# Two-layer transformer trunk with differential and multi-pattern causal attention

A Trainium2 kernel in Tile, and a series of changes to it. Each change is traced through the code, then its result is given.

The kernel runs two layers of projections, differential and multi-pattern attention, gating and a per-layer embedding step for 512 tokens of width 1024. Each fp32 projection operand is split into an `F32R` high half and a low remainder, and `PASSES` multiplies the halves in three matmuls that accumulate in one PSUM bank. The weights that `part` uses pass through `STG`, or `OF[:, 4:6]` for the fourth load, by DMA, are split by `high` on ScalarE and `low` on VectorE or GpSimd into five `RING` slots, and are read by `part` on TensorE. `Plan` gives each TensorE piece a start on a modelled clock, which advances by the piece's length, and puts every other item at the end of the last piece at or before its place, or at `6.0 * t` where there is none, plus its offset. `run` calls everything in that order under `manual_schedule`, and data dependencies follow the order of the calls, so each buffer must be written by an earlier call than the one that reads it.

## The inputs

The reference program's inputs, by name, type and shape:

~~~text
x: float32 [1, 512, 1024]
p: float32 [2, 1, 512, 256]
attn_norm_gain: float32 [2, 1024]
w_in: float32 [2, 1024, 4096]
w_out: float32 [2, 1024, 1024]
lambda_q1: float32 [2, 64]
lambda_k1: float32 [2, 64]
lambda_q2: float32 [2, 64]
lambda_k2: float32 [2, 64]
subln_gain: float32 [2, 128]
ple_norm_gain: float32 [2, 1024]
w_ple_gate: float32 [2, 1024, 1024]
w_ple: float32 [2, 256, 1024]
final_norm_gain: float32 [1024]
~~~

## The kernel

This version passes the check below.

~~~python
import bisect
import math
import numpy as np
import concourse.bass as bass
from concourse import mybir
from concourse.masks import make_identity
F32 = mybir.dt.float32
F32R = mybir.dt.float32r
AF = mybir.ActivationFunctionType
OP = mybir.AluOpType
PSUM = bass.MemoryType.PSUM
DRAM = bass.MemoryType.DRAM
D = 1024
S = 512
DEPTH = 2
HD = 64
PLE = 256
T = S // 128
KB = D // 128
ROPE_THETA = 500000.0
ROPE_DIM = 16
NEG = -1.0e30
EPS = 1e-6
SUB_EPS = 1e-5
QOFF = [0, 128, 384, 768]
UNITS = 48
def const_tables():
    half = ROPE_DIM // 2
    inv = np.power(np.float32(ROPE_THETA),
                   -np.arange(half, dtype=np.float32) * np.float32(2.0 / ROPE_DIM)).astype(np.float32)
    ang = (np.arange(S, dtype=np.float32)[:, None] * inv[None, :]).astype(np.float32)
    cos, sin = np.cos(ang).T, np.sin(ang).T
    c = np.ones((128, S), np.float32)
    s = np.zeros((128, S), np.float32)
    for h in (0, 64):
        c[h:h + half] = cos
        c[h + half:h + ROPE_DIM] = cos
        s[h:h + half] = -sin
        s[h + half:h + ROPE_DIM] = sin
    r = np.arange(128)[:, None]
    k = np.arange(512)[None, :]
    dist = 384 + r - k
    mult = (((dist >= 0) & (dist <= 128)).astype(np.int64) + ((dist >= 0) & (dist % 4 == 0))
            + ((dist >= 0) & (dist % 16 == 0)))
    ma = np.where(mult > 0, 8.0 * np.log(np.maximum(mult, 1)), NEG).astype(np.float32)
    md = np.where(dist >= 0, 0.0, NEG).astype(np.float32)
    return np.ascontiguousarray(np.stack([c, s, ma, md], axis=1))
class Plan:
    def __init__(self):
        self.pieces, self.items = [], []
    def pe(self, t, us, f, *a):
        self.pieces.append((t, len(self.pieces), us, f, a))
    def at(self, t, us, f, *a):
        self.items.append((t, us, f, a))
    def run(self):
        clock, places, times, todo = 0.0, [], [], []
        for t, n, us, f, a in sorted(self.pieces, key=lambda x: x[:2]):
            todo.append((clock, 0, n, f, a))
            places.append(t)
            clock += us
            times.append(clock)
        for n, (t, us, f, a) in enumerate(self.items):
            i = bisect.bisect_right(places, t)
            todo.append(((times[i - 1] if i else 6.0 * t) + us, 1, n, f, a))
        for _, _, _, f, a in sorted(todo, key=lambda x: x[:3]):
            f(*a)
SEQ = ["vd", "d0", "d1", "va", "a0", "a1", "gd", "ga", "o0", "o1", "p0", "p1"]
QD = [7.6, 8.6, 9.6, 10.6, 11.6, 12.6, 13.6, 14.6]
QA = [19.6, 20.6, 21.6, 22.6, 23.6, 24.6, 25.6, 26.6]
LT, LP, LO = 1.5, 2.15, 1.1
PASSES = ((0, 0), (0, 1), (1, 0))
TO = [0, 512, 896, 1152]
def trunk(tc, x, p, attn_gain, w_in, w_out, lq1, lk1, lq2, lk2, subln, ple_gain, w_gate, w_ple,
          final_gain, tables, out):
    nc = tc.nc
    x2 = x.rearrange("b s d -> (b s) d")
    out2 = out.rearrange("b s d -> (b s) d")
    ACT, DVE, POOL, mm = nc.scalar, nc.vector, nc.gpsimd, nc.tensor.matmul
    with tc.tile_pool(name="sb", bufs=1) as sb, tc.tile_pool(name="ps", bufs=1, space=PSUM) as psp, \
            tc.tile_pool(name="dr", bufs=1, space=DRAM) as drp:
        XY = [sb.tile([128, 16 * 512], F32R, name=f"xy{i}") for i in range(2)]
        NPAIR = 5
        RING = sb.tile([128, NPAIR, 2, 2, 512], F32R, name="ring")
        NSTG = 3
        STG = sb.tile([128, NSTG, 2, 512], F32, name="stg")
        QK = sb.tile([128, 2, 5, 512], F32R, name="qk")
        NT = sb.tile([128, 3, 512], F32R, name="nt")
        FR = sb.tile([128, 12 * 512], F32, name="fr")
        PT = sb.tile([128, 2, 1280], F32R, name="pt")
        OF = sb.tile([128, 8, 512], F32, name="of")
        MISC = sb.tile([128, 3, 512], F32, name="misc")
        CT = sb.tile([128, 4, 512], F32, name="ct")
        IDT = sb.tile([128, 128], F32, name="idt")
        ST = sb.tile([128, 192], F32, name="st")
        hsave = drp.tile([S, D], F32, name="hsave")
        BANK = [psp.tile([128, 512], F32, name=f"b{i}") for i in range(8)]
        C, SN, MA, MD = (CT[:, i, :] for i in range(4))
        NHALF = ST[:, 0:4]
        LAM = [ST[:, 4 + l:5 + l] for l in range(DEPTH)]
        GSUB = [ST[:, 8 + l:9 + l] for l in range(DEPTH)]
        SS = ST[:, 16:32]
        RS = ST[:, 32:36]
        VAR = ST[:, 36:40]
        DST = ST[:, 40:56]
        HST = ST[:, 64:128]
        GROW = MISC[0:1, 1:3, :].rearrange("p a n -> p (a n)")
        FRB = FR.rearrange("p (b n) -> p b n", n=512)
        def H(t, h):
            return FRB[:, 2 * t + h, :]
        def HT(t):
            return FR[:, 1024 * t:1024 * (t + 1)]
        def XN(t, h):
            return FRB[:, 8 + 2 * (t % 2) + h, :]
        PB = [FR[:, 1280 * i:1280 * (i + 1)] for i in range(3)]
        RT = [[FR[:, 3840 + 1024 * i + 512 * j:3840 + 1024 * i + 512 * (j + 1)] for j in range(2)]
              for i in range(2)]
        def UT(reg, lo, kb):
            return XY[reg][:, (8 * lo + kb) * 512:(8 * lo + kb + 1) * 512]
        def UT4(reg, lo, k0, t):
            v = XY[reg][:, (8 * lo + k0) * 512:(8 * lo + k0 + 4) * 512]
            return v.rearrange("p (k n) -> p k n", n=512)[:, :, t * 128:(t + 1) * 128]
        def VD(reg, j):
            return XY[reg][:, j * 1024:(j + 1) * 1024].rearrange("p (h s d) -> p h s d", h=4, s=2)
        def VA(reg, j):
            return XY[reg][:, 4096 + j * 1024:4096 + (j + 1) * 1024].rearrange(
                "p (h s d) -> p h s d", h=8, s=2)
        GN = [OF[:, 2 * i:2 * i + 2, :].rearrange("p a n -> p (a n)") for i in range(2)]
        PTF = OF[:, 4:6, :]
        TH = [OF[:, 6 + i, :] for i in range(2)]
        PLT = [PT[:, i, 0:1024].rearrange("p (k n) -> p k n", k=2) for i in range(2)]
        plan = Plan()
        at, pe = plan.at, plan.pe
        nbank = [0]
        NWARM = 11
        def bank():
            nbank[0] += 1
            return BANK[2 + (nbank[0] - 1) % 6]
        def move(dst, src):
            nc.sync.dma_start(dst.bitcast(F32), src.bitcast(F32))
        loads = []
        def add_pair(t, us, src, hi, lo, eng):
            loads.append((t, us, src, hi, lo, eng))
        def stage(n):
            return OF[:, 4:6, :] if n == NSTG else STG[:, (n - (n > NSTG)) % NSTG]
        def emit_loads():
            order = sorted(range(len(loads)), key=lambda i: loads[i][:2])
            for n, i in enumerate(order):
                t, us, src, hi, lo, eng = loads[i]
                st = stage(n)
                def load(st=st, src=src):
                    nc.sync.dma_start(st, src)
                def high(st=st, hi=hi):
                    ACT.activation(hi, st, AF.Copy)
                def low(k, st=st, hi=hi, lo=lo, eng=eng):
                    eng[k].tensor_sub(lo[:, k], st[:, k], hi[:, k])
                if n <= NSTG:
                    at(-10, 55.0 + 0.1 * n, load)
                else:
                    prev = loads[order[n - NSTG - (n < 2 * NSTG + 1)]]
                    at(prev[0], prev[1] + 3.5, load)
                at(t, us, high)
                for k in range(2):
                    at(t, us + 1.0 + 0.5 * k, low, k)
        npair = [0]
        def chunk(s0, src, k0=0):
            slots = {}
            for r in range(4):
                slot = npair[0] % NPAIR
                npair[0] += 1
                row = (r + k0 // 2) % 4
                slots[row] = slot
                if s0 == 0:
                    t, us = -10, 64.7 + 1.4 * r
                    eng = [DVE, POOL]
                else:
                    t, us = (s0 - 1.5, 0.0) if r == 0 else (s0 - 1 + 0.25 * r, 0.1)
                    eng = [POOL, POOL] if r < 3 else [DVE, POOL]
                add_pair(t, us, src[row], RING[:, slot, 0], RING[:, slot, 1], eng)
            def w(lo, kb):
                return RING[:, slots[kb // 2], lo, kb % 2, :]
            return w
        nunit = [0]
        def unit(s, w, ureg, kind, idx, done, k0=0):
            o = BANK[nunit[0] % 2]
            nunit[0] += 1
            def part(i):
                kb = (i + k0) % KB
                for n, (ul, wl) in enumerate(PASSES):
                    if kind == "tok":
                        a, b = UT(ureg, ul, kb)[:, idx * 128:(idx + 1) * 128], w(wl, kb)
                    else:
                        a, b = w(wl, kb)[:, idx * 128:(idx + 1) * 128], UT(ureg, ul, kb)
                    mm(o, a, b, start=(i == 0 and n == 0), stop=(i == KB - 1 and n == 2))
            for i in range(KB):
                pe(s + i / 8, 0.648, part, i)
            done(s + 0.99, o)
        def sumsq(t, h, eng=ACT):
            acc = SS[:, 2 * t + h:2 * t + h + 1]
            if eng is ACT:
                ACT.activation(XN(t, h), H(t, h), AF.Square, scale=1.0 / 32, accum_out=acc)
            else:
                DVE.tensor_tensor_reduce(XN(t, h), H(t, h), H(t, h), scale=1.0 / D, scalar=0.0,
                                         op0=OP.mult, op1=OP.add, accum_out=acc)
        def rstd(t):
            DVE.tensor_scalar(VAR[:, t:t + 1], SS[:, 2 * t:2 * t + 1], SS[:, 2 * t + 1:2 * t + 2],
                              EPS, op0=OP.add, op1=OP.add)
            POOL.tensor_tensor(RS[:, t:t + 1], VAR[:, t:t + 1], NHALF[:, 0:1], op=OP.pow)
        def xn(t, h, gain):
            DVE.scalar_tensor_tensor(XN(t, h), H(t, h), RS[:, t:t + 1],
                                     gain[:, 512 * h:512 * (h + 1)], op0=OP.mult, op1=OP.mult)
        def norm_T(t0, us0, tt, t, gain, reg):
            at(t0, us0, rstd, t)
            for h in range(2):
                at(t0, us0 + 1.0 + 0.7 * h, xn, t, h, gain)
                b = {}
                def tr(h=h, b=b):
                    b[0] = bank()
                    for k in range(4):
                        nc.tensor.transpose(b[0][:, k * 128:(k + 1) * 128],
                                            XN(t, h)[:, k * 128:(k + 1) * 128], IDT)
                def hi(h=h, b=b):
                    ACT.activation(UT4(reg, 0, 4 * h, t), b[0].rearrange("p (k n) -> p k n", n=128), AF.Copy)
                def lo(h=h, b=b):
                    DVE.tensor_sub(UT4(reg, 1, 4 * h, t), b[0].rearrange("p (k n) -> p k n", n=128),
                                   UT4(reg, 0, 4 * h, t))
                pe(tt + 0.13 * h, 0.436, tr)
                at(tt + 0.13 * h, 0.1, hi)
                at(tt + 0.13 * h, 0.65, lo)
        def load_gain(i, src):
            nc.sync.dma_start(GN[i], src.partition_broadcast(128))
        def setup():
            DVE.memset(PT[:, 0, 0:512].bitcast(F32), 0.0)
            DVE.memset(NHALF, -0.5)
            ACT.activation(ST[:, 132:136], NHALF, AF.Exp)
            make_identity(nc, IDT)
        def load_x(t, h=None):
            cols = slice(0, D) if h is None else slice(512 * h, 512 * h + 512)
            nc.sync.dma_start(HT(t)[:, cols], x2[t * 128:(t + 1) * 128, cols])
        def load_first_gain():
            nc.sync.dma_start(GROW, attn_gain[0].unsqueeze(0))
        def first_gain():
            POOL.partition_broadcast(GN[0], GROW)
        def warm_up():
            b = bank()
            for i in range(NWARM):
                mm(b, PT[:, 0, 0:128], PT[:, 0, 0:512], start=(i == 0), stop=(i == NWARM - 1))
        def load_tables(i):
            nc.sync.dma_start(CT[:, 2 * i:2 * i + 2, :], tables[:, 2 * i:2 * i + 2, :])
        LR = MISC[:, 0, :].rearrange("p (l a d) -> p l a d", l=DEPTH, a=4)
        def load_lambdas():
            for l in range(DEPTH):
                for a, v in enumerate((lq1, lk1, lq2, lk2)):
                    nc.sync.dma_start(LR[:, l, a, :], v[l].partition_broadcast(128))
                nc.sync.dma_start(GSUB[l], subln[l].rearrange("(p o) -> p o", o=1))
        def lambdas():
            tmp = ST[:, 128:132]
            for l in range(DEPTH):
                for c in range(2):
                    DVE.tensor_tensor_reduce(MISC[:, 1, 0:64], LR[:, l, 2 * c], LR[:, l, 2 * c + 1],
                                             scale=1.0, scalar=0.0, op0=OP.mult, op1=OP.add,
                                             accum_out=tmp[:, 2 * l + c:2 * l + c + 1])
            ACT.activation(tmp, tmp, AF.Exp)
            for l in range(DEPTH):
                li = 0.8 - 0.6 * math.exp(-0.3 * l)
                DVE.scalar_tensor_tensor(LAM[l], tmp[:, 2 * l + 1:2 * l + 2], -li,
                                         tmp[:, 2 * l:2 * l + 1], op0=OP.add, op1=OP.subtract)
                DVE.tensor_scalar(GSUB[l], GSUB[l], 0.5 * (1.0 - li), None, op0=OP.mult)
        def st(us, f, *a):
            at(-10, 60 + us, f, *a)
        st(-9, setup)
        st(-8, load_x, 0, 0)
        st(-7, load_x, 0, 1)
        st(-6, load_first_gain)
        for t in range(1, T):
            st(-4 + 0.5 * t, load_x, t)
        at(0, 0.5, load_tables, 0)
        at(0, 0.6, load_tables, 1)
        at(0, 0.7, load_lambdas)
        at(3.5, 0, lambdas)
        st(2.0, first_gain)
        pe(-3, 6.0, warm_up)
        pe(-0.05, 1.2, lambda: None)
        for h in range(2):
            st(2.0 + 0.6 * h, sumsq, 0, h, (ACT, DVE)[h])
        norm_T(-10, 63.2, -0.9, 0, GN[0], 0)
        for t in range(1, T):
            for h in range(2):
                at(t - 1, 0.1 * h, sumsq, t, h, (ACT, DVE)[h])
            norm_T(t - 1, 1.0, t - 0.3, t, GN[0], 0)
        nP = [0]
        nst = [0]
        def softmax_rows(b, pr, e, mask):
            r = {}
            buf = QK[:, pr % 2]
            q, k1, k2 = buf[:, e], buf[:, 2 + e], buf[:, 4]
            a = slice(64 * e, 64 * e + 64)
            def qk(i):
                if i == 0:
                    r["P"] = PB[nP[0] % 3]
                    nP[0] += 1
                    s = HST[:, 16 * (nst[0] % 4):16 * (nst[0] % 4) + 16]
                    nst[0] += 1
                    r["m"], r["d"], r["r"] = (s[:, 4 * j:4 * j + 4] for j in range(3))
                if i in (0, 2, 3):
                    r["b"] = bank()
                o = r["b"][:, 128:384] if i == 1 else r["b"][:, 0:(i + 1) * 128]
                r[i] = o
                n = (i + 1) * 128
                mm(o, q[:, i * 128:(i + 1) * 128], k1[:, 0:n], start=True, stop=False)
                mm(o, q[a, i * 128:(i + 1) * 128], k2[a, 0:n], start=False, stop=True)
            def pq(i):
                return r["P"][:, QOFF[i]:QOFF[i] + (i + 1) * 128]
            def mx(i):
                DVE.tensor_tensor_reduce(pq(i), r[i], mask[:, 512 - (i + 1) * 128:], scale=-0.125,
                                         scalar=3.0e38, op0=OP.add, op1=OP.min,
                                         accum_out=r["m"][:, i:i + 1])
            def ex(i):
                ACT.activation(pq(i), pq(i), AF.Exp, bias=r["m"][:, i:i + 1], scale=-1.0,
                               accum_out=r["d"][:, i:i + 1])
            def rec():
                DVE.reciprocal(r["r"], r["d"])
            for i in range(4):
                pe(b + (0.0, 0.01, 0.13, 0.26)[i], (0.11, 0.22, 0.33, 0.43)[i], qk, i)
                at(b + (0.01, 0.01, 0.13, 0.26)[i], 0.1 + 0.05 * i, mx, i)
                at(b + 0.26, (0.3, 0.7, 1.2, 1.8)[i], ex, i)
            at(b + 0.26, 2.6, rec)
            r["pq"] = pq
            return r
        def transposed(tb, r):
            bk = {}
            W, O = [512, 384, 384], [0, 512, 896]
            def tr(g):
                bk[g] = bank()
                c = 0
                for j in ((0,), (1,), (2, 3))[g]:
                    for i in range(j, 4):
                        nc.tensor.transpose(bk[g][:, c:c + 128], r["pq"](i)[:, j * 128:(j + 1) * 128], IDT)
                        c += 128
            def hi(g):
                ACT.activation(PT[:, 0, O[g]:O[g] + W[g]], bk[g][:, :W[g]], AF.Copy)
            def lo(g):
                DVE.tensor_sub(PT[:, 1, O[g]:O[g] + W[g]], bk[g][:, :W[g]], PT[:, 0, O[g]:O[g] + W[g]])
            for g in range(3):
                pe(tb + 0.13 * g, (0.436, 0.327, 0.327)[g], tr, g)
                at(tb + 0.13 * g, 0.1, hi, g)
                at(tb + 0.13 * g, 0.65, lo, g)
        def head_a(l, B, pr, e, vreg):
            b = B + QA[2 * pr + e]
            r = softmax_rows(b, pr, e, MA)
            def norm(i):
                DVE.tensor_scalar(r["pq"](i), r["pq"](i), r["r"][:, i:i + 1], 0.5, op0=OP.mult, op1=OP.mult)
            for i in range(4):
                at(b + 0.26, 2.7 + 0.25 * i, norm, i)
            transposed(b + LT, r)
            o = {}
            def pv(j):
                if j == 0:
                    o[0] = bank()
                v = VA(vreg, j)[:, 2 * pr + e].rearrange("p s d -> p (s d)")
                for lo in range(2):
                    mm(o[0][:, j * 128:], v, PT[:, lo, TO[j]:TO[j] + 512 - j * 128],
                       start=(j == 0 and lo == 0), stop=(j == 3 and lo == 1))
            def ev1():
                ACT.activation(MISC[0:64, e, :], o[0][64:128, :], AF.Copy)
            def ev2():
                DVE.tensor_add(OF[64 * e:64 * e + 64, pr, :], o[0][0:64, :], MISC[0:64, e, :])
            for j in range(4):
                pe(b + LP + 0.05 * j, (0.432, 0.324, 0.216, 0.216)[j], pv, j)
            at(b + LP + 0.15, 0.1, ev1)
            at(b + LP + 0.15, 0.65, ev2)
        def head_d(l, B, pr, vreg):
            r1 = softmax_rows(B + QD[2 * pr], pr, 0, MD)
            b = B + QD[2 * pr + 1]
            r2 = softmax_rows(b, pr, 1, MD)
            def lam():
                DVE.tensor_scalar(r2["r"], r2["r"], LAM[l], None, op0=OP.mult)
            def comb(i):
                DVE.tensor_scalar(r2["pq"](i), r2["pq"](i), r2["r"][:, i:i + 1], None, op0=OP.mult)
                DVE.scalar_tensor_tensor(r1["pq"](i), r1["pq"](i), r1["r"][:, i:i + 1], r2["pq"](i),
                                         op0=OP.mult, op1=OP.add)
            at(b + 0.26, 2.7, lam)
            for i in range(4):
                at(b + 0.26, 2.8 + 0.5 * i, comb, i)
            transposed(b + LT, r1)
            o = {}
            def pv(i):
                if i % 2 == 0:
                    o[i // 2] = bank()
                ob = o[i // 2][:, (i % 2) * 256:(i % 2) * 256 + 256]
                for j in range(i + 1):
                    v = VD(vreg, j)[:, pr].rearrange("p s d -> p (s d)")
                    for lo in range(2):
                        c = TO[j] + (i - j) * 128
                        mm(ob, PT[:, lo, c:c + 128], v, start=(j == 0 and lo == 0),
                           stop=(j == i and lo == 1))
            tmp = MISC[:, 0, :].rearrange("p (i d) -> p i d", i=4)
            ot = MISC[:, 1, :].rearrange("p (i d) -> p i d", i=4)
            jk = MISC[:, 2, 0:128]
            def half(g, s):
                return o[g].rearrange("p (i s d) -> p i s d", i=2, s=2)[:, :, s, :]
            def ev1(g):
                ACT.activation(tmp[:, 2 * g:2 * g + 2, :], half(g, 1), AF.Copy)
            def ev2(g):
                DVE.tensor_add(ot[:, 2 * g:2 * g + 2, :], half(g, 0), tmp[:, 2 * g:2 * g + 2, :])
            def sq(i):
                ACT.activation(jk, ot[:, i, :], AF.Square, accum_out=DST[:, i:i + 1])
            def rs():
                DVE.tensor_scalar(DST[:, 4:8], DST[:, 0:4], 1.0 / 128, SUB_EPS, op0=OP.mult, op1=OP.add)
                POOL.tensor_tensor(DST[:, 8:12], DST[:, 4:8], NHALF, op=OP.pow)
            def sc():
                DVE.tensor_mul(ot, ot, DST[:, 8:12].unsqueeze(2).to_broadcast([128, 4, 128]))
            def tr():
                o[2] = bank()
                for i in range(4):
                    nc.tensor.transpose(o[2][:, i * 128:(i + 1) * 128], ot[:, i, :], IDT)
            def ev3():
                ACT.activation(OF[:, 4 + pr, :], o[2], AF.Copy, scale=GSUB[l])
            for i in range(4):
                pe(b + LP + 0.07 * i, 0.218 * (i + 1), pv, i)
            for g in range(2):
                at(b + LP + 0.07 + 0.14 * g, 0.1, ev1, g)
                at(b + LP + 0.07 + 0.14 * g, 0.45, ev2, g)
            e = b + LP + 0.21
            for i in range(4):
                at(e, 0.8 + 0.3 * i, sq, i)
            at(e, 2.1, rs)
            at(e, 3.4, sc)
            pe(e + LO, 0.436, tr)
            at(e + LO, 0.1, ev3)
        SHUF = list(range(8, 16)) + list(range(8)) + list(range(16, 32))
        nrt = [0]
        def qk_done(pr, isk):
            def done(t, o):
                r = {}
                buf = QK[:, pr % 2]
                def rot1():
                    r[0] = RT[nrt[0] % 2]
                    nrt[0] += 1
                    DVE.stream_shuffle(r[0][1], o, SHUF)
                    DVE.tensor_mul(r[0][0], o, C)
                def rot2():
                    POOL.tensor_mul(r[0][1], r[0][1], SN)
                    POOL.tensor_add(r[0][0], r[0][0], r[0][1])
                def hi():
                    ACT.activation(NT[:, 2 * isk], r[0][0], AF.Copy)
                def lo():
                    DVE.tensor_sub(buf[:, 4] if isk else NT[:, 1], r[0][0], NT[:, 2 * isk])
                def place_hi():
                    for e in range(2):
                        src = NT[64 * e:64 * e + 64, 2 * isk]
                        move(buf[64 * e:64 * e + 64, 2 * isk + e], src)
                        if isk:
                            move(buf[64 - 64 * e:128 - 64 * e, 2 + e], src)
                def place_lo():
                    for e in range(2):
                        move(buf[64 - 64 * e:128 - 64 * e, e], NT[64 * e:64 * e + 64, 1])
                at(t, 0.05, rot1)
                at(t, 1.3, rot2)
                at(t, 3.9, hi)
                at(t, 4.4, place_hi)
                at(t, 4.4, lo)
                if not isk:
                    at(t, 5.0, place_lo)
            return done
        def v_done(view, nh):
            def done(t, o):
                src = o.rearrange("p (h d) -> p h d", h=nh)
                def hi():
                    ACT.activation(view[:, :, 0, :], src, AF.Copy)
                def lo():
                    DVE.tensor_sub(view[:, :, 1, :], src, view[:, :, 0, :])
                at(t, 0.05, hi)
                at(t, 0.6, lo)
            return done
        def gate_done(kb, ureg, lo_from):
            def done(t, o):
                sg = MISC[:, 2, :]
                def f():
                    ACT.activation(sg, o, AF.Tanh, scale=0.5)
                    DVE.scalar_tensor_tensor(sg, sg, 1.0, o, op0=OP.add, op1=OP.mult)
                def g():
                    DVE.tensor_mul(OF[:, kb, :], OF[:, kb, :], sg)
                def hi():
                    ACT.activation(UT(ureg, 0, kb), OF[:, kb, :], AF.Copy)
                def lo():
                    DVE.tensor_sub(UT(ureg, 1, kb), OF[:, kb, :], UT(ureg, 0, kb))
                at(t, 0.05, f)
                at(t, 1.3, g)
                at(t, 2.0, hi)
                at(max(t, lo_from + 0.1 * (kb % 4)), 2.5, lo)
            return done
        def wout_done(t, h):
            def done(s, o):
                def add():
                    DVE.tensor_add(H(t, h), H(t, h), o)
                at(s, 0.05, add)
                at(s, 0.7, sumsq, t, h)
            return done
        def ple_done(t, h, r):
            def done(s, o):
                th = TH[t % 2]
                def f():
                    ACT.activation(th, o, AF.Tanh, scale=0.5)
                    DVE.scalar_tensor_tensor(th, th, 1.0, r[0], op0=OP.add, op1=OP.mult)
                def g():
                    DVE.tensor_add(H(t, h), H(t, h), th)
                at(s, 0.05, f)
                at(s, 1.3, g)
                at(s, 1.9, sumsq, t, h)
            return done
        for l in range(DEPTH):
            B = UNITS * l
            X, Y = l % 2, 1 - l % 2
            wi = w_in[l]
            at_of = {name: B + 4 * i for i, name in enumerate(SEQ)}
            def qk_chunk(name, g):
                s0 = at_of[name]
                w = chunk(s0, wi[CHUNK[name]])
                for n, c in enumerate((0, 2, 1, 3)):
                    unit(s0 + n, w, X, "col", c, qk_done(2 * g + n // 2, n % 2))
            def v_chunk(name, view, nh):
                s0 = at_of[name]
                w = chunk(s0, wi[CHUNK[name]])
                for t in range(T):
                    unit(s0 + t, w, X, "tok", t, v_done(view(Y, t), nh))
            def g_chunk(name, kb0):
                s0 = at_of[name]
                w = chunk(s0, wi[CHUNK[name]])
                for i in range(4):
                    unit(s0 + i, w, X, "col", i, gate_done(kb0 + i, Y, B + QA[7] + LP + 0.2))
            def o_chunk(name, h):
                s0 = at_of[name]
                w = chunk(s0, w_out[l, h], 4)
                for t in range(T):
                    unit(s0 + t, w, Y, "tok", t, wout_done(t, h), 4)
                    if h:
                        norm_T(s0 + t + 0.99, 1.4, s0 + t + 2.2, t, GN[1], X)
            def p_chunk(name, h):
                s0 = at_of[name]
                w = chunk(s0, w_gate[l, h])
                for t in range(T):
                    r = {}
                    def ple_mm(t=t, r=r):
                        r[0] = bank()
                        n = 0
                        for kb in range(2):
                            for ul, wl in PASSES:
                                mm(r[0], PLT[ul][:, kb, t * 128:(t + 1) * 128], QK[:, h, 2 * wl + kb, :],
                                   start=(n == 0), stop=(n == 5))
                                n += 1
                    pe(s0 + t + 0.7, 1.296, ple_mm)
                    unit(s0 + t, w, X, "tok", t, ple_done(t, h, r))
                    e = s0 + t + 0.99
                    if h and l + 1 < DEPTH:
                        def save(t=t):
                            nc.sync.dma_start(hsave[t * 128:(t + 1) * 128, :], HT(t))
                        at(e, 2.0, save)
                        norm_T(e, 2.6, s0 + t + 2.4, t, GN[0], Y)
                    elif h:
                        def fin(t=t):
                            rstd(t)
                            for k in range(2):
                                xn(t, k, GN[0])
                                nc.sync.dma_start(out2[t * 128:(t + 1) * 128, 512 * k:512 * k + 512], XN(t, k))
                        at(e, 2.6, fin)
            for name in SEQ:
                if name == "vd":
                    v_chunk(name, VD, 4)
                elif name == "va":
                    v_chunk(name, VA, 8)
                elif name[0] == "d":
                    qk_chunk(name, int(name[1]))
                elif name[0] == "a":
                    qk_chunk(name, int(name[1]))
                elif name == "gd":
                    g_chunk(name, 4)
                elif name == "ga":
                    g_chunk(name, 0)
                elif name[0] == "o":
                    o_chunk(name, int(name[1]))
                else:
                    p_chunk(name, int(name[1]))
            for pr in range(4):
                head_d(l, B, pr, Y)
                for e in range(2):
                    head_a(l, B, pr, e, Y)
            def reload(t, l=l):
                nc.sync.dma_start(HT(t), (x2 if l == 0 else hsave)[t * 128:(t + 1) * 128, :])
            for t in range(T):
                at(B + 29.6 + 0.1 * t, 0, reload, t)
            def load_p(l=l):
                nc.sync.dma_start(PTF, p[l])
            def p_hi(kb):
                ACT.activation(PLT[0][:, kb, :], PTF[:, kb, :], AF.Copy, scale=0.5)
            def p_lo(kb):
                DVE.scalar_tensor_tensor(PLT[1][:, kb, :], PTF[:, kb, :], 0.5, PLT[0][:, kb, :],
                                         op0=OP.mult, op1=OP.subtract)
            at(B + 33.0, 0, load_p)
            for kb in range(2):
                at(B + 35.3 + 0.3 * kb, 0.1, p_hi, kb)
                at(B + 35.3 + 0.3 * kb, 0.65, p_lo, kb)
            at(B + 33.1, 0, load_gain, 1, ple_gain[l])
            at(B + 33.2, 0, load_gain, 0, attn_gain[l + 1] if l + 1 < DEPTH else final_gain)
            for h in range(2):
                add_pair(B + 36.4 + 2 * h, 0, w_ple[l, h, 0], QK[:, h, 0:2], QK[:, h, 2:4], [POOL, POOL])
        emit_loads()
        with tc.manual_schedule():
            plan.run()
_INS = ["x", "p", "attn_norm_gain", "w_in", "w_out", "lambda_q1", "lambda_k1", "lambda_q2", "lambda_k2",
        "subln_gain", "ple_norm_gain", "w_ple_gate", "w_ple", "final_norm_gain"]
def layout(name, a):
    a = np.asarray(a)
    if name == "p":
        a = a[:, 0].transpose(0, 2, 1).reshape(DEPTH, 2, 128, S).transpose(0, 2, 1, 3)
    elif name in ("w_in", "w_out", "w_ple_gate", "w_ple"):
        if name == "w_in":
            qa, ka, va, ga, qd, kd, vd, gd = np.split(a, 8, axis=2)
            cols = [c[:, :, 256 * g:256 * g + 256] for q, k in ((qa, ka), (qd, kd)) for g in range(2) for c in (q, k)]
            a = np.concatenate(cols + [va, ga, vd, gd], axis=2)
        d, k, n = a.shape
        a = a.reshape(d, k // 256, 2, 128, n // 512, 512).transpose(0, 4, 1, 3, 2, 5)
    return np.ascontiguousarray(a)
CHUNK = {"a0": 0, "a1": 1, "d0": 2, "d1": 3, "va": 4, "ga": 5, "vd": 6, "gd": 7}
def kernel(**inputs):
    import concourse.bacc as _bacc
    import concourse.tile as _tile
    from concourse.bass_utils import run_bass_kernel_spmd as _run
    nc = _bacc.Bacc("TRN2", target_bir_lowering=False, num_devices=1)
    arrays, args = {}, []
    for name in _INS + ["tables"]:
        a = const_tables() if name == "tables" else layout(name, inputs[name])
        arrays[f"in_{name}_dram"] = a
        args.append(nc.dram_tensor(f"in_{name}_dram", a.shape, mybir.dt.from_np(a.dtype),
                                   kind="ExternalInput").ap())
    args.append(nc.dram_tensor("out_0_dram", (1, S, D), F32, kind="ExternalOutput").ap())
    with _tile.TileContext(nc) as tc:
        trunk(tc, *args)
    r = _run(nc, [arrays], core_ids=[0])
    return r.results[0]["out_0_dram"]
~~~

## The check

Each version is built for the chip and then run in the instruction-level simulator with its race detector on. The run must end, and the outputs must be finite and agree with the reference within bounds. A version can fail by a data race (a PSUM bank conflict among them), a semaphore race, a deadlock, NaN or inf, wrong values, a read of memory that it has not written, or a refusal by the build. The simulator fills memory that was never written with NaN and refuses most reads of bytes that still belong to an earlier tile. Tile gives a tile its slot at its first write; tiles of one tag take their slots in the order in which the code first writes them, while other ready work may be reordered; a deadlock over slots is found when the kernel is built.

## Change 1, to the kernel above

~~~diff
--- before.py
+++ after.py
@@ -103,7 +103,6 @@
         VAR = ST[:, 36:40]
         DST = ST[:, 40:56]
         HST = ST[:, 64:128]
-        GROW = MISC[0:1, 1:3, :].rearrange("p a n -> p (a n)")
         FRB = FR.rearrange("p (b n) -> p b n", n=512)
         def H(t, h):
             return FRB[:, 2 * t + h, :]
@@ -131,7 +130,6 @@
         plan = Plan()
         at, pe = plan.at, plan.pe
         nbank = [0]
-        NWARM = 11
         def bank():
             nbank[0] += 1
             return BANK[2 + (nbank[0] - 1) % 6]
@@ -154,7 +152,7 @@
                 def low(k, st=st, hi=hi, lo=lo, eng=eng):
                     eng[k].tensor_sub(lo[:, k], st[:, k], hi[:, k])
                 if n <= NSTG:
-                    at(-10, 55.0 + 0.1 * n, load)
+                    at(-9.0, 0.1 * n, load)
                 else:
                     prev = loads[order[n - NSTG - (n < 2 * NSTG + 1)]]
                     at(prev[0], prev[1] + 3.5, load)
@@ -228,22 +226,23 @@
                 at(tt + 0.13 * h, 0.65, lo)
         def load_gain(i, src):
             nc.sync.dma_start(GN[i], src.partition_broadcast(128))
+        GROW = MISC[0:1, 1:3, :].rearrange("p a n -> p (a n)")
+        ONES = MISC[0:1, 0, 0:128]
         def setup():
-            DVE.memset(PT[:, 0, 0:512].bitcast(F32), 0.0)
             DVE.memset(NHALF, -0.5)
             ACT.activation(ST[:, 132:136], NHALF, AF.Exp)
+            DVE.memset(ONES, 1.0)
             make_identity(nc, IDT)
         def load_x(t, h=None):
             cols = slice(0, D) if h is None else slice(512 * h, 512 * h + 512)
             nc.sync.dma_start(HT(t)[:, cols], x2[t * 128:(t + 1) * 128, cols])
-        def load_first_gain():
+        def first_gain():
             nc.sync.dma_start(GROW, attn_gain[0].unsqueeze(0))
-        def first_gain():
-            POOL.partition_broadcast(GN[0], GROW)
-        def warm_up():
-            b = bank()
-            for i in range(NWARM):
-                mm(b, PT[:, 0, 0:128], PT[:, 0, 0:512], start=(i == 0), stop=(i == NWARM - 1))
+        def gain_all():
+            for h in range(2):
+                b = bank()
+                mm(b, ONES, GROW[:, 512 * h:512 * (h + 1)], start=True, stop=True)
+                DVE.tensor_copy(GN[0][:, 512 * h:512 * (h + 1)], b)
         def load_tables(i):
             nc.sync.dma_start(CT[:, 2 * i:2 * i + 2, :], tables[:, 2 * i:2 * i + 2, :])
         LR = MISC[:, 0, :].rearrange("p (l a d) -> p l a d", l=DEPTH, a=4)
@@ -265,28 +264,23 @@
                 DVE.scalar_tensor_tensor(LAM[l], tmp[:, 2 * l + 1:2 * l + 2], -li,
                                          tmp[:, 2 * l:2 * l + 1], op0=OP.add, op1=OP.subtract)
                 DVE.tensor_scalar(GSUB[l], GSUB[l], 0.5 * (1.0 - li), None, op0=OP.mult)
-        def st(us, f, *a):
-            at(-10, 60 + us, f, *a)
-        st(-9, setup)
-        st(-8, load_x, 0, 0)
-        st(-7, load_x, 0, 1)
-        st(-6, load_first_gain)
+        at(-10, 0, setup)
+        at(-10, 1, load_x, 0, 0)
+        at(-10, 2, load_x, 0, 1)
+        at(-10, 3, first_gain)
         for t in range(1, T):
-            st(-4 + 0.5 * t, load_x, t)
+            at(-8, t, load_x, t)
         at(0, 0.5, load_tables, 0)
         at(0, 0.6, load_tables, 1)
         at(0, 0.7, load_lambdas)
         at(3.5, 0, lambdas)
-        st(2.0, first_gain)
-        pe(-3, 6.0, warm_up)
-        pe(-0.05, 1.2, lambda: None)
-        for h in range(2):
-            st(2.0 + 0.6 * h, sumsq, 0, h, (ACT, DVE)[h])
-        norm_T(-10, 63.2, -0.9, 0, GN[0], 0)
-        for t in range(1, T):
+        pe(-2, 0, gain_all)
+        pe(-0.95, 5.0, lambda: None)
+        pe(-0.05, 1.5, lambda: None)
+        for t in range(T):
             for h in range(2):
                 at(t - 1, 0.1 * h, sumsq, t, h, (ACT, DVE)[h])
-            norm_T(t - 1, 1.0, t - 0.3, t, GN[0], 0)
+            norm_T(t - 1, 1.0, t - (0.3 if t else 0.9), t, GN[0], 0)
         nP = [0]
         nst = [0]
         def softmax_rows(b, pr, e, mask):
~~~

The change removes the `PT` warm-up matmuls, builds `GN[0]` by multiplying `ONES` with `GROW` on TensorE instead of `POOL.partition_broadcast`, and re-times the start-up items. Two things are to be checked: whether `gain_all` is emitted after `GROW` and `ONES` are written and before `xn` reads `GN[0]`, and whether each first-chunk `RING` half is written before `part` reads it.

`setup`, which sets `ONES`, has no piece at or before place -10 and lands at -60; `first_gain`, whose DMA fills `GROW`, lands at -57. `gain_all` is the first piece, at clock 0 with length 0. By the Trainium skill's page "TensorE: Matmul & The Clock Gate" a matmul is `lhsT.T @ rhs`, so the one-row `ONES` spreads each half of `GROW` over 128 partitions, and `tensor_copy` stores it in `GN[0]`. `xn` of block 0 is called at 2.0 and 2.7. `load_lambdas`, which rewrites row 0 of `MISC`, comes at 8.72. Both operands are ready, and `GN[0]` is written before `xn`.

The pieces before `part` 0 take 5.0, 0.436, 0.436 and 1.5, so it starts at 7.372, and each next `part` at least 0.648 later. Slot r gets `high` at 4.7 + 1.4r and `low` at 5.7 + 1.4r and 6.2 + 1.4r. Parts 0 and 1 (7.372, 8.02) follow 5.7 and 6.2; parts 6 and 7 (11.26 and 11.908 or more) follow 9.9 and 10.4. Slots 1 and 2 lie between with similar margins, so every half is written first.

Verdict: it passes the check.

Result: the version passed the check.

## Change 2, on top of change 1

~~~diff
--- before.py
+++ after.py
@@ -168,7 +168,7 @@
                 row = (r + k0 // 2) % 4
                 slots[row] = slot
                 if s0 == 0:
-                    t, us = -10, 64.7 + 1.4 * r
+                    t, us = -1.0, 1.4 + 1.5 * r
                     eng = [DVE, POOL]
                 else:
                     t, us = (s0 - 1.5, 0.0) if r == 0 else (s0 - 1 + 0.25 * r, 0.1)
~~~

The change anchors the first chunk's split into `RING` at place -1.0 with offsets `1.4 + 1.5 * r`, instead of at place -10. Two things are to be checked: whether `high` and both `low` calls of each slot are emitted before the `part` that reads that slot, and whether each following `load` into a `STG` slot is emitted after the `low` calls that read its previous contents.

`gain_all`, at place -2 with length 0, is the only piece at or before place -1.0, so the new anchor is clock 0. Slot r gets `high` at 1.4 + 1.5r and its `low` calls at 2.4 + 1.5r and 2.9 + 1.5r. Pieces of 5.0, 0.436, 0.436 and 1.5 stand before `part` 0, which starts at 7.372. Slots 0 to 2 are complete at 5.9. Slot 3 has its `low` calls at 6.9 and 7.4, and its readers, parts 6 and 7, start at 11.26 or later. Every half precedes its reader.

The keys (-1.0, 1.4) to (-1.0, 5.9) still sort ahead of the next chunk's (2.5, 0.0), so the numbering of loads is unchanged. Loads 4, 5 and 6 take `STG` slots 0, 1 and 2 and are anchored on loads 0, 1 and 2 by `prev[1] + 3.5`: 4.9, 6.4 and 7.9. The last `low` calls on those slots come at 2.9, 4.4 and 5.9. From load 7 on, the slot's previous holder is load n - 3, the one `prev` names, so 3.5 again exceeds the last `low` at 1.5. No contents are overwritten early.

Verdict: it passes the check.

Result: the version passed the check.

## Change 3, to the kernel above

~~~diff
--- before.py
+++ after.py
@@ -170,7 +170,7 @@
                 row = (r + k0 // 2) % 4
                 slots[row] = slot
                 if s0 == 0:
-                    t, us = -10, 64.7 + 1.4 * r
+                    t, us = -1.0, 1.4 + 1.5 * r
                     eng = [DVE, POOL]
                 else:
                     t, us = (s0 - 1.5, 0.0) if r == 0 else (s0 - 1 + 0.25 * r, 0.1)
~~~

The change anchors the first chunk's `high` and `low` calls at place -1.0 with offsets `1.4 + 1.5 * r`, leaving the warm-up and its clock as they are. Two things are to be checked: whether both `low` calls of each `RING` slot are emitted before the `part` that reads its low half, and whether later `load` calls into `STG` still follow the last read of each slot.

`warm_up` is the only piece at or before place -1.0, and its length is 6.0, so the anchor is clock 6.0. Slot 0 gets `high` at 7.4 and its `low` calls at 8.4 and 8.9. `part` 0 starts after pieces of 6.0, 0.436, 0.436 and 1.2, at 8.072. Its first matmul reads `w(0, 0)`, the high half, already written. Its second takes `(0, 1)` from `PASSES` and reads `w(1, 0)`, the low half of slot 0, whose first writer is the `low` call at 8.4. That matmul is called 0.328 before the write, and dependencies follow call order, so it does not wait for it. Part 1 at 8.72 is likewise ahead of 8.9, and part 2 at 9.368 ahead of slot 1's `low` at 9.9.

Loads 4, 5 and 6 reuse the `STG` slots at 10.9, 12.4 and 13.9, and the last `low` calls on those slots come at 8.9, 10.4 and 11.9. The staging order holds; the kernel stops at `part` 0, which reads `RING` bytes that no call has written.

Verdict: it reads memory that it has not written, or goes out of bounds.

Result: the version read memory that it had not written, or went out of bounds.

~~~text
RuntimeError: Attempt to read data for sbuf tensor ring_65 (id: 8) accessed memory that's uninitialized
~~~

## Change 4, to the kernel above

~~~diff
--- before.py
+++ after.py
@@ -154,7 +154,7 @@
                 def low(k, st=st, hi=hi, lo=lo, eng=eng):
                     eng[k].tensor_sub(lo[:, k], st[:, k], hi[:, k])
                 if n <= NSTG:
-                    at(-10, 55.0 + 0.1 * n, load)
+                    at(-9.0, 0.1 * n, load)
                 else:
                     prev = loads[order[n - NSTG - (n < 2 * NSTG + 1)]]
                     at(prev[0], prev[1] + 3.5, load)
~~~

The change moves the first four weight loads from `at(-10, 55.0 + 0.1 * n, load)` to `at(-9.0, 0.1 * n, load)`, which gives them a different position in the start-up order. Two things are to be checked: whether the `STG` slots and `OF[:, 4:6]` keep the loaded weights until `high` and `low` read them, and whether `setup` and the `load_x` calls need nothing emitted ahead of these loads.

`stage(n)` gives the four loads separate targets: `STG` slots 0, 1 and 2, and `OF[:, 4:6, :]` for n = 3. No piece stands at or before place -9.0, so they land at -54.0 to -53.7. `high` reads target n at 4.7 + 1.4n, and the last `low` at 6.2 + 1.4n. Loads 4, 5 and 6 refill the `STG` slots at 8.2, 9.6 and 11.0, after the last `low` calls at 6.2, 7.6 and 9.0. `first_gain` at 2.0 writes `GN[0]`, which is `OF[:, 0:2, :]` and leaves `OF[:, 4:6, :]` alone. The weights stay in place until they are split.

`setup` now follows at -9, and the `load_x` calls at -8, -7, -3.5, -3.0 and -2.5. A weight load reads a DRAM input and writes only `STG` or `OF`. `setup` writes `PT`, `ST` and `IDT`, and `load_x` writes `FR`. The two groups share no byte and neither reads the other's output, so either order on the sync queue is sound, and each later reader depends on its own DMA.

Verdict: it passes the check.

Result: the version passed the check.

## Change 5, on top of change 2

~~~diff
--- before.py
+++ after.py
@@ -130,6 +130,7 @@
         plan = Plan()
         at, pe = plan.at, plan.pe
         nbank = [0]
+        NWARM = 10
         def bank():
             nbank[0] += 1
             return BANK[2 + (nbank[0] - 1) % 6]
@@ -152,7 +153,7 @@
                 def low(k, st=st, hi=hi, lo=lo, eng=eng):
                     eng[k].tensor_sub(lo[:, k], st[:, k], hi[:, k])
                 if n <= NSTG:
-                    at(-9.0, 0.1 * n, load)
+                    at(-10, 55.0 + 0.1 * n, load)
                 else:
                     prev = loads[order[n - NSTG - (n < 2 * NSTG + 1)]]
                     at(prev[0], prev[1] + 3.5, load)
~~~

The change defines `NWARM = 10` and moves the first four weight loads from `at(-9.0, 0.1 * n, load)` to `at(-10, 55.0 + 0.1 * n, load)`. Two things are to be checked: whether each of these loads is emitted before the `high` that reads its `STG` slot or `OF[:, 4:6]`, and whether the kernel is complete without any `warm_up` that uses `NWARM`.

Place -10 has no piece at or before it, so load n lands at -60 + 55.0 + 0.1n, which is -5.0 to -4.7. The `high` calls are anchored at place -1.0, where `gain_all` has ended at clock 0, and run at 1.4, 2.9, 4.4 and 5.9. Between them `gain_all` writes `GN[0]`, which is `OF[:, 0:2, :]`, beside load 3's `OF[:, 4:6, :]`. Loads 4 to 6 refill `STG` at 4.9, 6.4 and 7.9, after the last `low` calls at 2.9, 4.4 and 5.9. Each load precedes its `high`, and its data stays until it is split.

The version it starts from has no `warm_up` piece, so `NWARM` is a plain assignment. The empty piece of 5.0 holds the clock: the transposes of block 0 start at 5.0 and 5.436, after `xn` at 2.0 and 2.7. `PT`, which is not zeroed, gets its columns from `hi` and `lo` in `transposed`, whose groups stand at places 10.1, 10.23 and 10.36. The first `pv` reads it at 10.75, at least three 0.648 parts later. No reader depends on a warm-up.

Verdict: it passes the check.

Result: the version passed the check.
